# A change to a kernel

A Trainium2 kernel in Tile. Each change is traced through the code before it is run; then its result is given, and at the end why.

## The inputs

From the reference program:

~~~python
D_MODEL = 1024
BATCH = 1
SEQ = 512
DEPTH = 1
DEC_BATCH = 1
DEC_SEQ = 64
PAST_LEN = 512
CHUNK = 64
HEAD_DIM = 64
N_HEADS = D_MODEL // HEAD_DIM
RWKV_W = N_HEADS * HEAD_DIM
LORA_W = 64
LORA_A = 64
LORA_G = 128
SHIFT_W = 3 * RWKV_W + LORA_W + LORA_A + LORA_G
GMLP_W = D_MODEL
GMLP_CHUNK = 128
GMLP_GC = 128
GMLP_GROUPS = GMLP_W // GMLP_GC
IN_W = SHIFT_W + 2 * GMLP_W + 2 * D_MODEL
D_FF = -(-8 * D_MODEL // (3 * 256)) * 256
RMS_EPS = 1e-6
GN_EPS = 64e-5
LN_EPS = 1e-5
kernel_name = "rwkv7_gmlp_griffin_merge_stream_step"
_drawn_inputs = setup_inputs
def setup_inputs(seed: int = 0) -> dict:
    key = jax.random.key(seed)
    ks = jax.random.split(key, 32)
    nrm = lambda k, shape, s: jax.random.normal(k, shape, jnp.float32) * s
    L = DEPTH
    return {
        "x_prompt": nrm(ks[0], (BATCH, SEQ, D_MODEL), 1.0),
        "x_sample": nrm(ks[1], (DEC_BATCH, DEC_SEQ, D_MODEL), 1.0),
        "state_shift": nrm(ks[2], (L, DEC_BATCH, 1, SHIFT_W), 1.0),
        "state_wkv": nrm(ks[3], (L, DEC_BATCH, N_HEADS, HEAD_DIM, HEAD_DIM), 0.1),
        "g_pre_mix": 1.0 + nrm(ks[4], (L, D_MODEL), 0.05),
        "w_in": nrm(ks[5], (L, D_MODEL, IN_W), D_MODEL ** -0.5),
        "mu_shift": jax.random.uniform(ks[6], (L, SHIFT_W), jnp.float32),
        "w0": jax.random.uniform(ks[7], (L, RWKV_W), jnp.float32, -4.0, -0.5),
        "w_lora_w": nrm(ks[8], (L, LORA_W, RWKV_W), 0.5 * LORA_W ** -0.5),
        "a0": nrm(ks[9], (L, RWKV_W), 0.1),
        "w_lora_a": nrm(ks[10], (L, LORA_A, RWKV_W), 0.5 * LORA_A ** -0.5),
        "w_lora_g": nrm(ks[11], (L, LORA_G, RWKV_W), LORA_G ** -0.5),
        "k_k": 0.85 + nrm(ks[12], (L, RWKV_W), 0.05),
        "k_a": 1.0 + nrm(ks[13], (L, RWKV_W), 0.05),
        "r_k": nrm(ks[14], (L, N_HEADS, HEAD_DIM), 0.1),
        "gn_g": 1.0 + nrm(ks[15], (L, RWKV_W), 0.05),
        "gn_b": nrm(ks[16], (L, RWKV_W), 0.01),
        "ln_v_g": 1.0 + nrm(ks[17], (L, GMLP_W), 0.05),
        "ln_v_b": nrm(ks[18], (L, GMLP_W), 0.01),
        "w_spatial": nrm(ks[19], (L, GMLP_GROUPS, GMLP_CHUNK, GMLP_CHUNK), GMLP_CHUNK ** -0.5),
        "b_spatial": 1.0 + nrm(ks[20], (L, GMLP_GROUPS, GMLP_CHUNK), 0.05),
        "w_proj_a": nrm(ks[21], (L, RWKV_W, D_MODEL), RWKV_W ** -0.5),
        "w_proj_b": nrm(ks[22], (L, GMLP_W, D_MODEL), GMLP_W ** -0.5),
        "w_o": nrm(ks[23], (L, D_MODEL, D_MODEL), D_MODEL ** -0.5),
        "g_post_mix": 1.0 + nrm(ks[24], (L, D_MODEL), 0.05),
        "g_pre_ffn": 1.0 + nrm(ks[25], (L, D_MODEL), 0.05),
        "w_gate": nrm(ks[26], (L, D_MODEL, D_FF), D_MODEL ** -0.5),
        "w_up": nrm(ks[27], (L, D_MODEL, D_FF), D_MODEL ** -0.5),
        "w_down": nrm(ks[28], (L, D_FF, D_MODEL), D_FF ** -0.5),
        "g_post_ffn": 1.0 + nrm(ks[29], (L, D_MODEL), 0.05),
    }
def setup_inputs(seed=0):
    import zlib
    import numpy as np
    out = dict(_drawn_inputs(seed))
    spreads = {}
    factors = {'gn_g': 3.276, 'gn_b': 27.933, 'ln_v_b': 5.817, 'b_spatial': 2.839}
    for name, (base, spread) in spreads.items():
        noise = np.random.default_rng([zlib.crc32(name.encode()), seed]).standard_normal(out[name].shape)
        drawn = base * np.exp(spread * noise) if base else spread * noise
        out[name] = __import__('jax').numpy.asarray(drawn.astype(out[name].dtype))
    for name, factor in factors.items():
        out[name] = (out[name] * factor).astype(out[name].dtype)
    return out
~~~

## The kernel

This version passes the check below. Parts that the changes do not touch are left out, as marked.

~~~python
import numpy as np
import concourse.bass as bass
from concourse import mybir
F32 = mybir.dt.float32
F32R = mybir.dt.float32r
ACT = mybir.ActivationFunctionType
ALU = mybir.AluOpType
AX = mybir.AxisListType
PSUM = bass.MemoryType.PSUM
P = 128
D = 1024
TS = 64
TP = 512
T = TS + TP
HALF = T // 2
NH = 16
HD = 64
NPAIR = NH // 2
NCH = T // 64
# ... lines 20 to 22 left out
KD = D // P
# ... lines 24 to 28 left out
HPO = 3000
# ... lines 30 to 32 left out
OAE = (0, 0, 0, 0, 0, 0, 0, 0)
FILL = (1, 0, 2, 6, 3, 3, 1, 2)
LAT = {
    "z0": 5.4, "z": 0.85, "n2": 4.9, "n2t": 0.4, "am0": 3.7, "am": 1.6, "tb0": 3.5, "tb": 0.8, "tv0": 4.6, "tv": 1.3, "bo0": 3.5, "bo": 0.4,
    "last": 0.4, "ln": 3.5, "oa": 3.9, "oaj": 0.15, "z1": 18.0, "zz": 1.5, "rs": 2.15, "rb": 2.8, "f": 1.1, "f0": 1.0, "sq": 0.44,
    "M": 5.5, "U": 18.5, "m1": 1.8, "m2": 1.7, "mp": 3.3, "mu": 2.0, "d0": 2.2, "d": 0.5, "e0": 1.5, "e1": 0.4, "y0": 1.0,
# ... lines 39 to 46 stand in the diff
_n = 0
for _name, _w in (
    ("g_pre_mix", 8), ("mu", 26), ("w0", 8), ("a0", 8), ("k_k", 8), ("k_a", 8), ("r_k", 8),
    ("gn_g", 8), ("gn_b", 8), ("g_post_mix", 8), ("g_pre_ffn", 8), ("g_post_ffn", 8), ("shift", 26),
):
# ... lines 52 to 54 left out
SB = 16
# ... lines 56 to 70 left out
def host_layout(a):
# ... lines 72 to 77 left out
    w_in = a["w_in"][0]
# ... lines 79 to 84 left out
    cols = lambda v: np.asarray(v).reshape(-1, P).T
    parts = [a["g_pre_mix"], a["mu_shift"], a["w0"], a["a0"], a["k_k"], a["k_a"], a["r_k"], a["gn_g"], a["gn_b"],
# ... lines 87 to 106 left out
    st = lambda v: np.asarray(v).reshape(NH, HD, HD).transpose(0, 2, 1)[None, None]
# ... lines 108 to 112 left out
class Weave:
    def __init__(self):
        self.now = 0.0
        self.events = {}
        self.items, self.queue, self.cur = [], [], None
    def signal(self, *ev):
        self.events[ev] = self.now
# ... lines 120 to 140 left out
    def convert(self, i=0, **kw):
        if self.queue and not self.queue[i][2]:
            it, raw, _ = self.queue[i]
            self.queue[i][1:] = it[2](raw, **kw), True
    def begin(self):
        if not self.queue:
            return None
        it, w, _ = self.queue.pop(0)
# ... lines 149 to 152 left out
    def run(self, *streams):
        waits = {s: 0.0 for s in streams}
        while waits if streams else True:
            go, first = None, None
            for s in waits:
# ... lines 158 to 161 left out
                if t is not None:
                    first = t if first is None else min(first, t)
# ... lines 164 to 182 left out
            self.now = first
def layer(tc, I, O):
    from contextlib import ExitStack
    nc = tc.nc
    pe, dve, act, pool, sp = nc.tensor, nc.vector, nc.scalar, nc.gpsimd, nc.sync
    f = lambda t: t.bitcast(F32)
    def mk(name, **kw):
# ... lines 190 to 196 stand in the diff
    vec = cp.tile([P, NVEC], F32, name="vec")
    ident = cst[:, C_ID:C_ID + P]
    bones = cst[:, C_ONES:C_ONES + P]
    mask = cst[:, C_MASK:C_MASK + P]
    one = cst[:, C_ONE:C_ONE + 1]
# ... lines 202 to 214 stand in the diff
        for d in rhs.shape[1:]:
            n *= d
        rows = lhsT.shape[0]
        if rhs.dtype == F32R:
            clk.now += 0.011 + n / 2400
        elif rows == P:
            clk.now += max(n, P) / 600
        else:
            clk.now += max(n / 1200, 0.02)
        return pe.matmul(out, lhsT, rhs, **kw)
    def mtrans(out, in_, idn):
        clk.now += 0.1
        return pe.transpose(out, in_, idn)
# ... lines 228 to 231 left out
    def wsplit(rawc, pin=False, own=None):
        raw, cols = rawc
# ... lines 234 to 240 left out
    def wload(src):
        return wsplit(wraw(src))
    def wblock(wsrc, kts=KD):
        return [wload(wsrc[:, k * P:min(k + KD, kts) * P]) for k in range(0, kts, KD)]
    def ahead(todo):
        raws, done = [], {}
        def load():
            if todo:
                key, src, own = todo.pop(0)
                raws.append((key, wraw(src), own))
        def split_next(n=1):
            for _ in range(n):
                if raws:
                    key, raw, own = raws.pop(0)
                    done.setdefault(key, []).append(wsplit(raw, pin=True, own=own and own()))
# ... lines 256 to 274 stand in the diff
        if scale is None:
            act.activation(hi, src, ACT.Copy)
            eng.tensor_tensor(lo, src, f(hi), ALU.subtract)
        else:
            act.activation(hi, src, ACT.Copy, scale=scale)
            dve.scalar_tensor_tensor(lo, src, scale, f(hi), ALU.mult, ALU.subtract)
        return hi, lo
    GRP = [(0, 64)] + [(64 + 128 * n, 128) for n in range(4)]
    def rstd_cols(out, m, sq, starts, s=None, more=None):
        s = ps1("rs") if s is None else s
        n = len(starts)
        for j, t0 in enumerate(starts):
            mmul(s[:, j:j + 1], sq[:, t0:t0 + P], one, start=True, stop=more is None)
            if more is not None:
                mmul(s[:, j:j + 1], more[:, t0:t0 + P], one, start=False, stop=True)
            clk.now += 0.1
        dve.tensor_scalar(m[:, 0:n], s[:, 0:n], 1.0 / D, RMS_EPS, ALU.mult, ALU.add)
        pool.tensor_tensor(out[:, 0:n], m[:, 0:n], mhalf[:, 0:n], ALU.pow)
# ... lines 293 to 302 left out
    EV = [{"hp": p_} for p_ in range(NPAIR)]
    lat = lambda n, p_: LAT.get(f"{n}@{p_}", LAT[n])
    R = {}
    def until(*ev):
        while ev not in clk.events:
            yield True
    def item(need, srcs, body):
# ... lines 310 to 343 stand in the diff
                    for i, (xx, w) in enumerate(((hh, hi), (hl, hi), (hh, lo))):
                        mmul(dst, xx[k][:, t0:t0 + n], w[:, wsl], start=k == 0 and i == 0, stop=k == KD - 1 and i == 2)
                    yield
                yield from until("vn")
                act.activation(R["vn"][j][0:n, qd * 256:(qd + 1) * 256], dst, ACT.Copy)
            clk.signal("gv", qd)
        return item(("A", NPAIR - 1), [I["w_gv"][qd, i] for i in range(2)], body)
    fillers = [(b, j, dst) for b, dst in ((BLK_GA, d_ga), (BLK_GB, d_gb), (BLK_U, d_u)) for j in range(8)]
    for _ in range(F0):
        clk.items.append(spill(*fillers.pop(0)))
    for p_ in range(NPAIR):
        for nm, b in (("k", BLK_K), ("r", BLK_R), ("v", BLK_V)):
            if p_ > 0 or nm == "v":
                clk.items.append(shift_block(nm, b, p_))
        for _ in range(FILL[p_]):
# ... lines 359 to 381 stand in the diff
    act.dma_start(vec, I["vec"])
    x, uh, ul, wf = [], [], [], []
    for k in range(KD):
        t = xp.tile([P, T], F32, name=f"x{k}")
        sp.dma_start(t, I["xT"][:, k, :])
        x.append(t)
# ... lines 388 to 392 left out
    omm = cp.tile([P, 26], F32, name="omm")
    pool.tensor_scalar(omm, VS("mu", 26), -1.0, 1.0, ALU.mult, ALU.add)
    first = cp.tile([P, 26, 2], F32, name="first")
    pool.memset(first, 0.0)
    pool.tensor_tensor(first[:, :, 0], VS("mu", 26), VS("shift", 26), ALU.mult)
# ... lines 398 to 409 left out
    for rows in (slice(0, 64), slice(64, 128)):
        pool.tensor_copy(eye[rows], ident[rows, rows])
    shc = cp.tile([P, 26, 2], F32, name="shc")
# ... lines 413 to 416 left out
    pf = [[ps1("pfw")[:, 0:HALF] for _ in range(2)], [ps1("pfw")[:, 0:HALF], ps1c("pfg")[:, 0:HALF]]]
    sqs = xp.tile([P, T], F32, name="xss")
    for k in range(KD):
        if k == 0:
            act.activation(sqs, x[k], ACT.Square)
            continue
        q = xp.tile([P, T], F32, tag="xsq", bufs=4, name="xsq")
        act.activation(q, x[k], ACT.Square)
        dve.tensor_tensor(sqs, sqs, q, ALU.add)
    r0m = xp.tile([P, 5], F32, name="r0m")
# ... lines 427 to 457 stand in the diff
    dar = lp.tile([P, T], F32R, name="dar")
    act.activation(dwr[0:64], tw[0:64], ACT.Copy)
# ... lines 460 to 466 stand in the diff
    dgh, dgl = split(lp, tg, "dg")
    hh, hl = [], []
    for k in range(KD):
        t = xp.tile([P, T], F32, tag="xsq", bufs=4, name="xn")
        dve.scalar_tensor_tensor(t, x[k], V("g_pre_mix", k), rs0, ALU.mult, ALU.mult)
        a, b = split(hp, t, f"h{k}", eng=(dve, pool)[k % 2])
        hh.append(a)
        hl.append(b)
    x_es.close()
    r2_es, rp2 = mk("rwkv2", side="right")
    r_es, rp = mk("rwkv", side="right")
    e_es, ep = mk("elem")
    fixed = lambda name, *shape: rp.tile([P, *shape], F32, name=name)
    IV = fixed("IV", 10, 64)
# ... lines 481 to 491 stand in the diff
        sp.dma_start(raw, I["w_lora"][hp_].rearrange("p a b -> p (a b)"))
        return raw
    def lora_w(raw, pin=True):
        parts = []
        keep = tc.keep_in_program_order if pin else lambda ins: ins
# ... lines 497 to 503 left out
    def elementwise(E):
        hp_ = E["hp"]
# ... lines 506 to 511 left out
        for dst, w0, xx, b0 in ((sgf, 0, dwr, 0), (ta, 128, dar, 8)):
# ... lines 513 to 518 left out
        act.activation(sgf, sgf, ACT.Identity, scale=0.5, bias=chalf)
        L = ep.tile([P, NCH, 64], F32, tag="L", name="L")
# ... lines 521 to 526 left out
        act.activation(EN, L, ACT.Exp, scale=CDEC)
# ... lines 528 to 530 left out
        q2 = ep.tile([P, T], F32, tag="L", name="q2")
        act.activation(q2, k, ACT.Square, scale=V("k_k", hp_))
        aq = ep.tile([P, T], F32, tag="aq", name="aq")
        act.activation(aq, ta, ACT.Identity, scale=nkk[:, hp_:hp_ + 1], bias=nkk[:, hp_:hp_ + 1])
        act.activation(ta, ta, ACT.Identity, scale=hka[:, hp_:hp_ + 1], bias=omka[:, hp_:hp_ + 1])
        pool.tensor_tensor(aq, aq, k, ALU.mult)
        if hp_ + 1 < NPAIR:
            lraw = lora_raw(hp_ + 1)
# ... lines 539 to 546 stand in the diff
        dve.reciprocal(rn, rn)
        rmul = ep.tile([P, 5, 2, P], F32, tag="rmul", name="rmul")
        pool.tensor_tensor(rmul.rearrange("p j h t -> p (j h) t"), mask.unsqueeze(1).broadcast_to([P, 10, P]), rn.unsqueeze(2).broadcast_to([P, 10, P]), ALU.mult)
        km = ta
        pool.tensor_tensor(km, ta, k, ALU.mult)
# ... lines 552 to 556 left out
        if hp_ > 1:
            yield (("chain", hp_ - 2), 0.0)
        AR = rp.tile([P, 2, T], F32, tag="AR", bufs=2, name="AR")
        BK = ep.tile([P, 2, T], F32, tag="BK", name="BK")
        by_chunk = lambda t: t.rearrange("p (c t) -> p c t", t=64)
        dve.scalar_tensor_tensor(by_chunk(AR[:, 0, :]), k3, V("k_k", hp_), EL[:, :, 0:64], ALU.mult, ALU.mult)
        dve.tensor_tensor(by_chunk(BK[:, 0, :]), aq3, EN, ALU.mult)
# ... lines 564 to 596 stand in the diff
            pool.tensor_tensor(by_chunk(BK[:, x, :]), by_chunk(BK[:, x, :]), EL[:, :, 64:65].broadcast_to([P, NCH, 64]), ALU.mult)
        clk.signal("A", hp_)
        if hp_ > 0:
# ... lines 600 to 616 stand in the diff
            yield LAT["tb"]
        pool.tensor_tensor(by_chunk(AR[:, 0, :]), eye.unsqueeze(1).broadcast_to([P, NCH, 64]), eC.unsqueeze(2).broadcast_to([P, NCH, 64]), ALU.mult)
        clk.signal("tb", hp_)
        if hp_ + 1 < NPAIR:
            lora[hp_ + 1] = lora_w(lraw)
        yield (("v", hp_), lat("tv0", hp_))
        v = E["v"]
# ... lines 624 to 631 left out
        WV = rp.tile([P, 10, HD], F32, tag="WV", name="WV")
        pw = [ps1("wv").rearrange("p (u v) -> p u v", v=HD) for _ in range(2)]
        for c, j, half_ in PLACES:
# ... lines 635 to 638 left out
        E.update(AR=AR, AK=AK, WV=WV, S0=S0)
# ... lines 640 to 649 left out
        for hs in HS:
# ... lines 651 to 657 left out
    def inverse(E):
        hp_, AB, di = E["hp"], E["AB"], d_inv[E["hp"]]
# ... lines 660 to 681 left out
        U = AB.rearrange("p j h t -> p (j h) t")
# ... lines 683 to 686 left out
        pp = ps1("m1")[:, 0:10 * SB].rearrange("p (c t) -> p c t", t=SB)
# ... lines 688 to 690 left out
        act.activation(PT, pp, ACT.Copy, scale=low)
        yield lat("m2", hp_)
        pp = ps1("m2")[:, 0:10 * SB].rearrange("p (c t) -> p c t", t=SB)
# ... lines 694 to 701 left out
        pp = ps1("mp")[:, 0:320].rearrange("p (c t) -> p c t", t=32)
# ... lines 703 to 705 left out
        for _, a1 in blocks:
            act.activation(PT[a1:a1 + 32], pp[a1:a1 + 32], ACT.Copy)
        yield lat("mu", hp_)
        pp = ps1("mu")[:, 0:320].rearrange("p (c t) -> p c t", t=32)
        for u in range(10):
            for _, a1 in blocks:
                mmul(pp[a1:a1 + 32, u], IV[a1:a1 + 32, u, 32:64], PT[a1:a1 + 32, u, :], start=True, stop=True)
        for _, a1 in blocks:
# ... lines 714 to 783 stand in the diff
                dve.tensor_tensor(dst, pc[:, i], add(c), ALU.add)
                if last:
                    sp.dma_start((O["wkv_s"] if c == 0 else O["wkv_p"])[hp_], dst)
            yield LAT["S"]
# ... lines 788 to 796 stand in the diff
    def finish(E):
        hp_, y = E["hp"], E["Y"]
        lh, ll = E["lg"]
        y3 = y.rearrange("p j (h v) -> p (j h) v", v=HD)
        m = rp2.tile([P, 10], F32, tag="gm", name="gm")
        mb = m.unsqueeze(2).broadcast_to([P, 10, HD])
        dve.tensor_reduce(m, y3, AX.X, ALU.add)
        dve.tensor_scalar(m, m, 1.0 / HD, None, ALU.mult)
        dve.tensor_tensor(y3, y3, mb, ALU.subtract)
        q = rp2.tile([P, 10, HD], F32, tag="gq", name="gq")
        act.activation(q, y3, ACT.Square)
        yield LAT["gn1"]
        dve.tensor_reduce(m, q, AX.X, ALU.add)
        dve.tensor_scalar(m, m, 1.0 / HD, GN_EPS, ALU.mult, ALU.add)
        pool.tensor_tensor(m, m, mhalf, ALU.pow)
        yield LAT["gn2"] + (LAT["last"] if hp_ == NPAIR - 1 else 0.0)
# ... lines 813 to 824 stand in the diff
        for hs in HS:
            ps = ps1("g")
            for n, (w, xx) in enumerate(((lh, dgh), (lh, dgl), (ll, dgh))):
                mmul(ps[:, 0:HALF], w, xx[:, hs], start=n == 0, stop=n == 2)
            dve.tensor_tensor(o[:, hs], o[:, hs], ps[:, 0:HALF], ALU.mult)
            yield 0.0
        sp.dma_start(d_oa[hp_], o)
# ... lines 832 to 835 left out
        for p_ in range(NPAIR):
# ... lines 837 to 850 left out
        for p_ in range(NPAIR):
# ... lines 852 to 854 left out
        for p_ in range(NPAIR):
# ... lines 856 to 858 left out
        for p_ in range(NPAIR):
# ... lines 860 to 905 left out
        for vn, (_, n) in zip(R["vn"], GRP):
# ... lines 907 to 927 left out
    def gate_in(src, tag="gin"):
# ... lines 929 to 965 left out
    last_w = lambda k0: lambda: [R["op"].tile([P, min(KD, NFF - k0) * P], F32R, name=f"w{k0}{n}") for n in "hl"]
    todo += [(("w_down", j), I["w_down"][j][:, k0 * P:min(k0 + KD, NFF) * P], last_w(k0) if j == 6 else None) for j in range(8) for k0 in range(0, NFF, KD)]
    psh = lambda name: psum.tile([P, 512], F32, tag="h", bufs=6, name=name)[:, 0:HALF]
    def whole(name, wb, xs, kts, step=None, ps=None, ks=None):
        ps = [psh(name) for _ in range(2)] if ps is None else ps
        for k in range(kts) if ks is None else ks:
            while len(xs[0]) <= k:
# ... lines 973 to 979 stand in the diff
        dst = psum.tile([P, 512], F32, tag="h", bufs=6, name=name)[:, 0:(cut, T - cut)[h]]
        for k in range(kts):
            while not ready(k):
# ... lines 983 to 989 stand in the diff
        wb = lambda j: ws.setdefault((name, j), [])
        for j in range(8 - nlast):
            ps = yield from whole("po", wb(j), xs, kts, lambda: step(j, 0))
            for h in range(2):
                evac(j, ps[h], HS[h])
# ... lines 995 to 1000 left out
    CUT = 320
    ENDS = ((0, 128, 192), (320, 448))
    def square_sum(q, acc, src, first, hs, eng=dve):
# ... lines 1004 to 1012 left out
        rstd_cols(r, m, acc, starts, more=more)
        yield LAT["rb"]
        b = ps1("rb")
        for j, t0 in enumerate(starts):
# ... lines 1017 to 1025 left out
    def norm1(h):
        hs = HS[h]
# ... lines 1028 to 1045 left out
        hs = HS[h]
# ... lines 1047 to 1054 left out
    def swiglu(j, pgu, ts, pin=False):
# ... lines 1056 to 1059 left out
        for h, (pg, _) in pgu.items():
# ... lines 1061 to 1065 left out
        for h, (_, pu) in pgu.items():
# ... lines 1067 to 1097 left out
        hs = (slice(0, CUT), slice(CUT, T))[h]
# ... lines 1099 to 1102 left out
        for j0, j1, eng in ((0, 2, pool), (2, 4, pool), (4, 6, dve), (6, 8, dve)):
# ... lines 1104 to 1107 left out
    def behind(ws, split_next):
# ... lines 1109 to 1111 left out
        ps_es, psum = mk("ps2", space=PSUM)
# ... lines 1113 to 1147 left out
        for j in range(8):
            if j < 3:
                xt.append(slot(4 + j))
            elif j < 5:
                xt.append(R["mp"].tile([P, D], F32, tag=("bias", "wsT")[j - 3], bufs=1, name="xt"))
            elif j < 7:
                xt.append(mixed("xt", bufs=2))
            else:
                xt.append(R["fp"].tile([P, T], F32, name="xt"))
# ... lines 1157 to 1160 left out
        for j in range(NF):
            for x, n in zip(ds, "hl"):
                x.append(R["dp0"].tile([P, T], F32R, name=f"d{j}{n}"))
# ... lines 1164 to 1193 left out
        R["xw"] = op.tile([P, 8, T], F32, name="xw")
        for j in range(8):
            sp.dma_start(R["xw"][:, j, :], d_x1[j])
        yield from normed_product("pd", ws, "w_down", lambda j, h: split_next(1 - h), ds, NFF, 2, evac3, CUT)
    def behind_split(started):
        ws, load, split_next = started
        split_next()
        load()
        return ws, split_next
# ... lines 1203 to 1210 stand in the diff
                ln_all(), norm3(0), norm3(1))
    R["o"].close()
    R["d0"].close()
    R["d"].close()
    w_es.close()
    c_es.close()
    ps_es.close()
def kernel(**inputs):
# ... lines 1219 to 1223 left out
    I = {k[3:]: nc.dram_tensor(k, v.shape, mybir.dt.from_np(v.dtype), kind="ExternalInput").ap() for k, v in arrays.items()}
# ... lines 1225 to 1229 left out
~~~

## The check

Each version is built for the chip and then run in the instruction-level simulator with its race detector on. The run must end, and the outputs must be finite and agree with the reference within bounds. A version can fail by a data race, a semaphore race, a deadlock, NaN or inf, wrong values, a read of memory that it has not written, or a refusal by the build. The simulator fills memory that was never written with NaN and refuses most reads of bytes that still belong to an earlier tile. Tile gives a tile its slot at its first write; tiles of one tag take their slots in the order in which the code first writes them, while other ready work may be reordered; a deadlock over slots is found when the kernel is built.

## Change 1, to the kernel above

~~~diff
--- before.py
+++ after.py
@@ -39,8 +39,6 @@
     "ch0": 3.0, "S": 1.6, "y": 0.5, "gn1": 4.0, "gn2": 6.0, "to": 3.5, "to1": 0.45, "g": 1.8,
     "am0@0": 6.4, "am0@1": 5.6, "n2@0": 1.4, "tb0@1": 2.9, "M@0": 3.4,
 }
-OFF = 224
-ZOFF = 448
 BLK_R, BLK_K, BLK_V, BLK_DW, BLK_DG = 0, 8, 16, 24, 25
 BLK_U, BLK_GV, BLK_GA, BLK_GB = 26, 34, 42, 50
 VEC = {}
@@ -190,7 +188,7 @@
         es = ExitStack()
         return es, es.enter_context(tc.tile_pool(name=name, bufs=1, **kw))
     ps_es, psum = mk("ps", space=PSUM)
-    nb = {"d": 2, "a": 3}
+    nb = {"a": 4}
     c_es, cp = mk("const")
     w_es, wp = mk("weights")
     cst = cp.tile([P, C_X0], F32, name="cst")
@@ -202,13 +200,10 @@
     low = cst[:, C_LOW:C_LOW + 1]
     V = lambda n, j=0: vec[:, VEC[n] + j:VEC[n] + j + 1]
     VS = lambda n, k: vec[:, VEC[n]:VEC[n] + k]
-    ps2 = lambda name: psum.tile([P, 1024], F32, tag="d", bufs=nb["d"], name=name)
+    psd = lambda name: psum.tile([P, 512], F32, tag="d", bufs=3, name=name)
     ps1 = lambda name: psum.tile([P, 512], F32, tag="a", bufs=nb["a"], name=name)
     ps1c = lambda name: psum.tile([P, 512], F32, tag="pc", bufs=1, name=name)
-    flat = lambda ps: ps[:, OFF:OFF + T]
-    zflat = lambda ps: ps[:, ZOFF:ZOFF + T]
     HS = (slice(0, HALF), slice(HALF, T))
-    HALVES = ((OFF, OFF + HALF, 0, HALF), (512, 512 + HALF, HALF, T))
     clk = Weave()
     def mmul(out, lhsT, rhs, **kw):
         n = 1
@@ -256,19 +251,12 @@
                     load()
         load()
         return done, load, split_next
-    def mm(ps, wb, xh, xl, k, kts, halves=(0, 1), outs=None, cut=HALF):
+    def mm(outs, wb, xh, xl, k, kts, halves=(0, 1), cut=HALF):
         hi, lo = wb[k // KD]
         ws = slice((k % KD) * P, (k % KD + 1) * P)
         for n, (w, x) in enumerate(((hi, xh), (hi, xl), (lo, xh))):
             for h in halves:
-                o0, o1, _, _ = HALVES[h]
-                dst = ps[:, o0:o1] if outs is None else outs[h]
-                mmul(dst, w[:, ws], x[k][:, h * cut:(cut, T)[h]], start=k == 0 and n == 0, stop=k == kts - 1 and n == 2)
-    def dense(ps, wsrc, xh, xl, kts=KD):
-        for k0 in range(0, kts, KD):
-            wb = wload(wsrc[:, k0 * P:min(k0 + KD, kts) * P])
-            for k in range(k0, min(k0 + KD, kts)):
-                mm(ps, {k0 // KD: wb}, xh, xl, k, kts)
+                mmul(outs[h], w[:, ws], x[k][:, h * cut:(cut, T)[h]], start=k == 0 and n == 0, stop=k == kts - 1 and n == 2)
     def split(p, src, name, scale=None, eng=dve):
         hi = p.tile([P, T], F32R, tag=name + "h", bufs=1, name=name + "h")
         lo = p.tile([P, T], F32R, tag=name + "l", bufs=1, name=name + "l")
@@ -310,34 +298,44 @@
         return (need, lambda: [wraw(src) for src in srcs], lambda raws, pin=True: [wsplit(r, pin=pin) for r in raws], body)
     def project(blk, done, need=None, after=None):
         def body(ws):
-            ps = ps2("pj")
-            for k in range(KD):
-                for h in range(2):
-                    mm(ps, ws, hh, hl, k, KD, halves=(h,))
+            held = []
+            for h in range(2):
+                ps = psd("pj")[:, 0:HALF]
+                for k in range(KD):
+                    mm({h: ps}, ws, hh, hl, k, KD, halves=(h,))
                     yield
-            while after is not None and after not in clk.events:
-                yield True
-            done(ps)
+                held.append((h, ps))
+                while h == 1 and after is not None and after not in clk.events:
+                    yield True
+                while held and (after is None or after in clk.events):
+                    done(*held.pop(0))
         return item(need, [I["w_in"][blk]], body)
     def shift_block(name, base, p_):
-        def done(ps):
-            EV[p_][name] = shifted(base + p_, name, ps=ps)
-            clk.signal(name, p_)
+        take = []
+        def done(h, ps):
+            if h == 0:
+                take.append(Shifted(base + p_, name))
+            EV[p_][name] = take[0](h, ps)
+            if h == 1:
+                clk.signal(name, p_)
         after = ("elem", p_ - 1) if p_ > 0 else None
         return project(base + p_, done, need=("A", p_ - 1) if p_ > 0 else None, after=after)
     def spill(base, j, dst, need=None):
-        def done(ps):
-            st = wp.tile([P, T], F32, tag="st", bufs=2, name="st")
+        st = []
+        def done(h, ps):
+            if h == 0:
+                st.append(wp.tile([P, T], F32, tag="st", bufs=2, name="st"))
             if base != BLK_U:
-                act.activation(st, flat(ps), ACT.Tanh, scale=0.5)
+                act.activation(st[0][:, HS[h]], ps, ACT.Tanh, scale=0.5)
             else:
-                act.activation(st, flat(ps), ACT.Copy)
-            sp.dma_start(dst[j], st)
+                act.activation(st[0][:, HS[h]], ps, ACT.Copy)
+            if h == 1:
+                sp.dma_start(dst[j], st[0])
         return project(base + j, done, need)
     def gv_quarter(qd):
         def body(ws):
             for j, (t0, n) in enumerate(GRP):
-                dst = ps2("gv")[0:n, 0:256]
+                dst = psd("gv")[0:n, 0:256]
                 for k in range(KD):
                     hi, lo = ws[k // 4]
                     wsl = slice((k % 4) * 256, (k % 4) * 256 + 256)
@@ -359,23 +357,27 @@
             clk.items.append(spill(*fillers.pop(0)))
     clk.items += [gv_quarter(qd) for qd in range(4)]
     clk.items += [spill(*x_, need=("chain", NPAIR - 1)) for x_ in fillers]
-    def shifted(blk, tag, pieces=None, ps=None, tp=None):
-        tp = ep if tp is None else tp
-        o = tp.tile([P, T], F32, tag=tag, name=tag)
-        q = tp.tile([P, T + 1], F32, tag="q", name="q")
-        if pieces is None:
-            src = flat(ps)
-            act.activation(shc[:, blk, :], ps[:, OFF + TS - 1:OFF + T:T - TS], ACT.Copy)
-        else:
-            src = o
-            for ps, hs in pieces:
+    class Shifted:
+        def __init__(self, blk, tag, tp=None, scale=False):
+            self.blk, self.tag, self.tp, self.scale = blk, tag, tp, scale
+        def __call__(self, h, ps):
+            blk, hs = self.blk, HS[h]
+            if h == 0:
+                tp = ep if self.tp is None else self.tp
+                self.o = tp.tile([P, T], F32, tag=self.tag, name=self.tag)
+                self.q = tp.tile([P, T + 1], F32, tag="q", name="q")
+            o, q = self.o, self.q
+            if self.scale:
                 dve.tensor_tensor(o[:, hs], ps, rs0[:, hs], ALU.mult)
-            act.activation(shc[:, blk, :], o[:, TS - 1:T:T - TS], ACT.Copy)
-        act.activation(q[:, 1:T + 1], src, ACT.Copy, scale=V("mu", blk))
-        act.activation(q[:, 0:TS + 1:TS], first[:, blk, :], ACT.Copy)
-        with tc.high_priority(HPO):
-            dve.scalar_tensor_tensor(o, src, omm[:, blk:blk + 1], q[:, 0:T], ALU.mult, ALU.add)
-        return o
+                ps = o[:, hs]
+            e = (TS, HALF)[h]
+            act.activation(shc[:, blk, h:h + 1], ps[:, e - 1:e], ACT.Copy)
+            act.activation(q[:, hs.start + 1:hs.stop + 1], ps, ACT.Copy, scale=V("mu", blk))
+            if h == 0:
+                act.activation(q[:, 0:TS + 1:TS], first[:, blk, :], ACT.Copy)
+            with tc.high_priority(HPO):
+                dve.scalar_tensor_tensor(o[:, hs], ps, omm[:, blk:blk + 1], q[:, hs], ALU.mult, ALU.add)
+            return o
     h_es, hp = mk("hpool", side="right")
     l_es, lp = mk("lora", side="right")
     x_es, xp = mk("xpool")
@@ -427,31 +429,39 @@
     r0 = xp.tile([P, 5], F32, name="r0")
     rs0 = cp.tile([P, T], F32, name="rs0")
     with tc.manual_schedule(engines={mybir.EngineType.PE}):
-        rb = ps2("rb")
-        pk = ps2("pk")
+        pk = [psd("pk")[:, 0:HALF]]
+        rb = [psd("rb"), ps1("rb")]
         for i, k in [(i, k) for i in range(2) for k in range(4)] + [(i, k) for k in range(4, KD) for i in range(2)]:
             if (i, k) == (0, KD - 1):
                 with tc.high_priority():
-                    rstd_cols(r0, r0m, sqs, [t0 for t0, _ in GRP], rb)
-            mm(None, wf[i], uh, ul, k, KD, outs=pf[i])
-        for k in range(1):
-            mm(pk, wf[2], uh, ul, k, KD)
+                    rstd_cols(r0, r0m, sqs, [t0 for t0, _ in GRP], rb[0])
+            mm(pf[i], wf[i], uh, ul, k, KD)
+        for k in range(2):
+            mm(pk, wf[2], uh, ul, k, KD, halves=(0,))
         with tc.high_priority():
             for j, (t0, n) in enumerate(GRP):
-                pe.matmul(rb[:, ZOFF + t0:ZOFF + t0 + n], r0[0:n, j:j + 1].broadcast_to([n, P]), ident[0:n, 0:n], start=True, stop=True)
-            act.activation(rs0, zflat(rb), ACT.Copy)
-        for k in range(1, KD):
-            mm(pk, wf[2], uh, ul, k, KD)
+                dst = rb[0][:, 64 + t0:64 + t0 + n] if j < 3 else rb[1][:, (j - 3) * P:(j - 2) * P]
+                pe.matmul(dst, r0[0:n, j:j + 1].broadcast_to([n, P]), ident[0:n, 0:n], start=True, stop=True)
+            act.activation(rs0[:, 0:320], rb[0][:, 64:384], ACT.Copy)
+            act.activation(rs0[:, 320:T], rb[1][:, 0:T - 320], ACT.Copy)
         kr = []
-        for ps in (pk, None):
-            if ps is None:
-                ps = ps2("pr")
-                dense(ps, I["w_in"][BLK_R], uh, ul)
+        for h in range(4):
+            if h == 2:
+                wr = wblock(I["w_in"][BLK_R])
+            if h == 0:
+                kr.append(wp.tile([P, T], F32, tag="st", bufs=2, name="st"))
+                ps, w = pk, wf[2]
+            else:
+                ps, w = [psd("pk")[:, 0:HALF]] * 2, wf[2] if h < 2 else wr
+            if h == 2:
+                kr.append(wp.tile([P, T], F32, tag="st", bufs=2, name="st"))
+            for k in range(2 if h == 0 else 0, KD):
+                mm(ps, w, uh, ul, k, KD, halves=(h % 2,))
+            if h == 3:
                 clk.prepare()
-            st = wp.tile([P, T], F32, tag="st", bufs=2, name="st")
-            act.activation(st, flat(ps), ACT.Copy)
-            kr.append(st)
-    xw = shifted(BLK_DW, "r", list(zip(pf[0], HS)), tp=xp)
+            act.activation(kr[-1][:, HS[h % 2]], ps[0], ACT.Copy)
+    take = Shifted(BLK_DW, "r", xp, True)
+    xw = [take(h, pf[0][h]) for h in range(2)][1]
     tw = xp.tile([P, T], F32, name="tw")
     act.activation(tw[0:64], xw[0:64], ACT.Tanh)
     dwr = lp.tile([P, T], F32R, name="dwr")
@@ -460,7 +470,8 @@
     dve.tensor_tensor(dwr[64:128], tw[0:64], f(dwr[0:64]), ALU.subtract)
     act.activation(dar[64:128], xw[64:128], ACT.Copy)
     dve.tensor_tensor(dar[0:64], xw[64:128], f(dar[64:128]), ALU.subtract)
-    xg = shifted(BLK_DG, "v", list(zip(pf[1], HS)), tp=xp)
+    take = Shifted(BLK_DG, "v", xp, True)
+    xg = [take(h, pf[1][h]) for h in range(2)][1]
     tg = xp.tile([P, T], F32, name="tg")
     act.activation(tg, xg, ACT.Tanh, scale=0.5)
     dve.tensor_scalar(tg, tg, 0.5, 0.5, ALU.mult, ALU.add)
@@ -481,11 +492,14 @@
     IT = fixed("IT", 10, 64)
     pool.memset(IV, 0.0)
     S = fixed("S", NCH + 1, HD)
-    pool.memset(S[:, 1, :], 0.0)
-    START = [min(j * P, T - P) for j in range(5)]
-    PLACES = [(START[j] // 64 + half_, j, half_) for j in range(5) for half_ in range(2)]
+    TD = fixed("TD", NCH, P)
+    pool.memset(TD, 0.0)
+    START, START2 = [min(j * P, T - P) for j in range(5)], [0, 128, 192, 320, 448]
+    PLACES, PLACES2 = [[(st[j] // 64 + half_, j, half_) for j in range(5) for half_ in range(2)] for st in (START, START2)]
     CHUNKS = [(c, j, half_) for c, j, half_ in PLACES if (j, half_) != (4, 0)]
     PLACE = {c: (j, half_) for c, j, half_ in CHUNKS}
+    PLACE2 = {c: (j, half_) for c, j, half_ in PLACES2 if (j, half_) != (2, 0)}
+    CROSS = [(c, c // 4) for i in range(4) for c in ((i, 4 + i) if i % 2 == 0 else (4 + i, i))] + [(8, 2)]
     HR = (slice(0, 64), slice(64, 128))
     def lora_raw(hp_):
         raw = lp.tile([P, 3 * P], F32, tag="lraw", bufs=1, name="lraw")
@@ -539,8 +553,7 @@
         yield (("k", hp_), lat("n2", hp_))
         s = ps1("n2")[:, 0:10].rearrange("p (j h) -> p j h", h=2)
         for j in range(5):
-            t0 = min(j * P, T - P)
-            mmul(s[:, j, :], q2[:, t0:t0 + P], bones[:, 0:P:64], start=True, stop=True)
+            mmul(s[:, j, :], q2[:, START2[j]:START2[j] + P], bones[:, 0:P:64], start=True, stop=True)
         clk.now += LAT["n2t"]
         rn = rp.tile([P, 10], F32, tag="rn", bufs=2, name="rn")
         dve.tensor_scalar(rn, s.rearrange("p j h -> p (j h)"), 1e-24, None, ALU.max)
@@ -564,33 +577,39 @@
         dve.tensor_tensor(by_chunk(BK[:, 1, :]), km3, EN, ALU.mult)
         dve.tensor_tensor(by_chunk(AR[:, 1, :]), r3, EL[:, :, 1:65], ALU.mult)
         yield lat("am0", hp_)
-        AB = rp.tile([P, 5, 2, P], F32, tag="AB", bufs=2, name="AB")
+        AB = rp.tile([P, 5, 2, 192], F32, tag="AB", bufs=2, name="AB")
         AK = rp.tile([P, 5, 2, P], F32, tag="AK", bufs=2, name="AK")
-        mul = (rmul, mask.unsqueeze(1).broadcast_to([P, 4, P]))
+        E["AB"] = AB
+        maskb = mask.unsqueeze(1).broadcast_to([P, 4, P])
         inner = lambda pm, rows_, rows, x, c: mmul(pm[rows_].rearrange("p (a t) -> p a t", t=64), BK[rows, x, c * 64:(c + 1) * 64], AR[rows, :, c * 64:(c + 1) * 64], start=True, stop=True)
-        for x, dst in enumerate((AB, AK)):
-            pm = [ps1("am").rearrange("p (j t) -> p j t", t=P) for _ in range(2)]
-            for c, j, half_ in PLACES[:8]:
-                for h, rows in enumerate(HR):
-                    inner(pm[h][:, j], HR[half_], rows, x, c)
-            for h in range(2):
-                dve.tensor_tensor(dst[:, 0:4, h, :], pm[h], rmul[:, 0:4, h, :] if x == 0 else mul[1], ALU.mult)
-            yield LAT["am"]
-        pm = [ps1("am").rearrange("p (j t) -> p j t", t=P) for _ in range(2)]
-        for c, j, half_ in PLACES[8:]:
+        banks = lambda: [ps1("am").rearrange("p (j t) -> p j t", t=P) for _ in range(2)]
+        pm = banks()
+        for c, j, half_ in PLACES2[:8]:
+            for h, rows in enumerate(HR):
+                inner(pm[h][:, j], HR[half_], rows, 0, c)
+        pn = banks()
+        for c, j, half_ in PLACES2[8:]:
             for x in range(2):
                 for h, rows in enumerate(HR):
-                    inner(pm[h][:, x], HR[half_], rows, x, c)
+                    inner(pn[h][:, x], HR[half_], rows, x, c)
         for h in range(2):
-            dve.tensor_tensor(AB[:, 4, h, :], pm[h][:, 0], rmul[:, 4, h, :], ALU.mult)
-        E["AB"] = AB
+            dve.tensor_tensor(AB[:, 0:4, h, 0:P], pm[h], rmul[:, 0:4, h, :], ALU.mult)
+        for h in range(2):
+            dve.tensor_tensor(AB[:, 4, h, 0:P], pn[h][:, 0], rmul[:, 4, h, :], ALU.mult)
         di = d_inv[hp_]
         for h in range(2):
             for b in range(64 // SB):
                 r0_ = 64 * h + SB * b
                 sp.dma_start(di[0, h, b].rearrange("u s t -> s u t"), AB[r0_:r0_ + SB].rearrange("p j h t -> p (j h) t")[:, :, SB * b:SB * b + SB])
         for h in range(2):
-            dve.tensor_tensor(AK[:, 4, h, :], pm[h][:, 1], mask, ALU.mult)
+            dve.tensor_tensor(AK[:, 4, h, :], pn[h][:, 1], mask, ALU.mult)
+        yield LAT["am"]
+        pm = banks()
+        for c, j, half_ in PLACES[:8]:
+            for h, rows in enumerate(HR):
+                inner(pm[h][:, j], HR[half_], rows, 1, c)
+        for h in range(2):
+            dve.tensor_tensor(AK[:, 0:4, h, :], pm[h], maskb, ALU.mult)
         eC = rp.tile([P, NCH], F32, tag="eC", bufs=2, name="eC")
         pool.tensor_copy(eC.unsqueeze(2), EL[:, :, 64:65])
         for x in range(2):
@@ -600,17 +619,18 @@
             yield (("wide", hp_ - 1), 0.0)
         yield lat("tb0", hp_)
         by_token = lambda n: rp.tile([P, 5, P], F32, tag=n, name=n)
-        At, Bt, Kt, Vt = [by_token(n) for n in ("At", "Bt", "Kt", "Vt")]
-        E.update(At=At, Bt=Bt, Kt=Kt, Vt=Vt)
+        At, Kt, Vt = [by_token(n) for n in ("At", "Kt", "Vt")]
+        E.update(At=At, Kt=Kt, Vt=Vt)
         rest = ps1("tr").rearrange("p (j v) -> p j v", v=P)
-        for i, (dst, src) in enumerate(((Bt, BK[:, 0, :]), (At, AR[:, 0, :]), (Kt, BK[:, 1, :]))):
+        for i, (dst, src) in enumerate(((AB, BK[:, 0, :]), (At, AR[:, 0, :]), (Kt, BK[:, 1, :]))):
             pt = ps1("tb").rearrange("p (j v) -> p j v", v=P)
             for j in range(5):
-                mtrans(pt[:, j] if j < 4 else rest[:, i], src[:, START[j]:START[j] + P], ident)
+                t0 = (START, START2)[i == 0][j]
+                mtrans(pt[:, j] if j < 4 else rest[:, i], src[:, t0:t0 + P], ident)
             if i == 0:
-                by_head = lambda t: t.rearrange("p j (h v) -> p (j h) v", v=HD)
                 for j0, j1, ps in ((0, 4, pt), (4, 5, rest[:, 0:1])):
-                    dve.tensor_tensor(by_head(dst[:, j0:j1]), by_head(ps), rn[:, 2 * j0:2 * j1].unsqueeze(2).broadcast_to([P, 2 * (j1 - j0), HD]), ALU.mult)
+                    u = slice(2 * j0, 2 * j1)
+                    dve.tensor_tensor(dst.rearrange("p j h t -> p (j h) t")[:, u, P:], ps.rearrange("p j (h v) -> p (j h) v", v=HD), rn[:, u].unsqueeze(2).broadcast_to([P, 2 * (j1 - j0), HD]), ALU.mult)
             else:
                 act.activation(dst[:, 0:4], pt, ACT.Copy)
                 act.activation(dst[:, 4], rest[:, i], ACT.Copy)
@@ -714,70 +734,69 @@
             act.activation(IT[a1:a1 + 32, :, 0:32], pp[a1:a1 + 32], ACT.Copy)
         yield (("tb", hp_), 0.0)
         yield lat("d0", hp_)
-        Bt, At, Kt, Vt, AR, AK, WV = (E[n] for n in ("Bt", "At", "Kt", "Vt", "AR", "AK", "WV"))
-        Bu = Bt.rearrange("p j (h v) -> p (j h) v", v=HD)
-        for u0, u1 in ((0, 4), (4, 8), (8, 10)):
-            pp = ps1("d").rearrange("p (u t) -> p u t", t=P)
-            for u in range(u0, u1):
-                for rows in HR:
-                    mmul(pp[rows, u - u0, 0:64], IT[rows, u, :], Bu[rows, u, :], start=True, stop=True)
-                for rows in HR:
-                    mmul(pp[rows, u - u0, 64:P], IT[rows, u, :], U[rows, u, 64:P], start=True, stop=True)
-            act.activation(U[:, u0:u1], pp[:, 0:u1 - u0], ACT.Copy)
-            yield LAT["d"]
-        yield LAT["e0"]
+        At, Kt, Vt, AR, AK, WV = (E[n] for n in ("At", "Kt", "Vt", "AR", "AK", "WV"))
+        pp = [ps1("d").rearrange("p (u t) -> p u t", t=P) for _ in range(3)]
+        for c, b in CROSS:
+            (j2, half2), (j, half_) = PLACE2[c], PLACE[c]
+            for h in range(2):
+                mmul(pp[b][HR[half_], 2 * (j % 2) + h], IT[HR[half2], 2 * j2 + h, :], AB[HR[half2], j2, h, 64:192], start=True, stop=True)
+        for b, rows, j0, j1 in ((0, slice(0, P), 0, 2), (1, slice(0, P), 2, 4), (2, HR[1], 4, 5)):
+            act.activation(AB[rows, j0:j1, :, 0:P].rearrange("p j h t -> p (j h) t"), pp[b][rows, 0:2 * (j1 - j0)], ACT.Copy)
+        yield (("values", hp_), LAT["e0"])
+        if hp_ > 0:
+            yield (("chain", hp_ - 1), 0.0)
         pe_ = [ps1("e").rearrange("p (j a t) -> p j a t", a=2, t=64) for _ in range(2)]
-        by_place = AR.rearrange("p a (c t) -> p c a t", t=64)
-        step = lambda ps, j, half_, h: mmul(ps[HR[h]].rearrange("p a t -> p (a t)"), At[HR[half_], j, HR[h]], AB[HR[half_], j, h, :], start=True, stop=True)
+        pq = [ps1("c") for _ in range(2)]
+        step = lambda ps, j, half_, h, **kw: mmul(ps[HR[h]].rearrange("p a t -> p (a t)"), At[HR[half_], j, HR[h]], AB[HR[half_], j, h, 0:P], stop=True, **kw)
         for j in range(4):
             for half_ in range(2):
                 for h in range(2):
-                    step(pe_[half_][:, j], j, half_, h)
+                    step(pe_[half_][:, j], j, half_, h, start=True)
+        for n in range(2):
+            for c, j, half_ in CHUNKS:
+                for h in range(2):
+                    w, x = (Kt[HR[half_], j, HR[h]], Vt[HR[half_], j, HR[h]]) if n == 0 else (AB[HR[half_], j, h, 64:P], WV[HR[half_], 2 * j + h, :])
+                    mmul(pq[half_][HR[h], j * HD:(j + 1) * HD], w, x, start=n == 0 and j == 0, stop=n == 1, skip_group_check=True)
+        pe8 = pq[1][:, 5 * HD:5 * HD + P].rearrange("p (j a t) -> p j a t", a=2, t=64)
+        for h in range(2):
+            step(pe8[:, 0], 4, 1, h, start=False, skip_group_check=True)
+        E["C"] = C = rp.tile([P, 2, 5, HD], F32, tag="C", name="C")
+        by_place = AR.rearrange("p a (c t) -> p c a t", t=64)
+        parts = [(pe_[0], slice(0, 8, 2)), (pe_[1], slice(1, 8, 2)), (pe8, slice(8, 9))]
+        for ps, cs in parts:
+            for rows in HR:
+                dve.tensor_tensor(TD[rows, cs, rows], ps[rows, :, 1, :], by_place[rows, cs, 0, :], ALU.add)
         for half_ in range(2):
-            dst = by_place[:, half_:8:2]
-            dve.tensor_tensor(dst, pe_[half_], dst, ALU.add)
-        yield (("values", hp_), 0.0)
-        yield LAT["e1"]
-        if hp_ > 0:
-            yield (("chain", hp_ - 1), 0.0)
-        E["C"] = C = rp.tile([P, 2, 5, HD], F32, tag="C", name="C")
-        pq = [ps1("c")[:, 0:320].rearrange("p (j v) -> p j v", v=HD) for _ in range(2)]
-        for n in range(2):
-            for i, (c, j, half_) in enumerate(CHUNKS):
-                for h in range(2):
-                    w, x = (Kt[HR[half_], j, HR[h]], Vt[HR[half_], j, HR[h]]) if n == 0 else (AB[HR[half_], j, h, 0:64], WV[HR[half_], 2 * j + h, :])
-                    mmul(pq[half_][HR[h], j], w, x, start=n == 0 and j == 0, stop=n == 1, skip_group_check=True)
-        for half_ in range(2):
-            act.activation(C[:, half_, 0:4 + half_], pq[half_][:, 0:4 + half_], ACT.Copy)
-        pe8 = ps1("e").rearrange("p (j a t) -> p j a t", a=2, t=64)
-        for h in range(2):
-            step(pe8[:, 0], 4, 1, h)
-        dve.tensor_tensor(by_place[:, 8:9], pe8[:, 0:1], by_place[:, 8:9], ALU.add)
+            n = 4 + half_
+            act.activation(C[:, half_, 0:n], pq[half_][:, 0:n * HD].rearrange("p (j v) -> p j v", v=HD), ACT.Copy)
+        for ps, cs in parts:
+            dve.tensor_tensor(by_place[:, cs, 1, :], ps[:, :, 0, :], by_place[:, cs, 1, :], ALU.add)
         clk.signal("inv", hp_)
         yield LAT["y0"]
         Y = rp2.tile([P, 5, P], F32, tag="Y", bufs=2, name="Y")
-        for j0, j1 in ((0, 4), (4, 5)):
-            py = ps1("y").rearrange("p (u v) -> p u v", v=HD)
-            for n in range(2):
-                for c, j, half_ in PLACES[2 * j0:2 * j1]:
-                    for h in range(2):
-                        rows, u = HR[half_], 2 * j + h
-                        w, x = (AK[rows, j, h, 64:P], Vt[rows, j, HR[h]]) if n == 0 else (AB[rows, j, h, 64:P], WV[rows, u, :])
-                        mmul(py[rows, u - 2 * j0], w, x, start=n == 0 and (j, h) == (j0, 0), stop=n == 1, skip_group_check=True)
-            act.activation(Y[:, j0:j1].rearrange("p j (h v) -> p (j h) v", v=HD), py[:, 0:2 * (j1 - j0)], ACT.Copy)
-            yield LAT["d"]
+        py = [ps1("y").rearrange("p (u v) -> p u v", v=HD) for _ in range(3)]
+        order = [x for c, b in CROSS for x in ([(c, b, *PLACE2[c])] + ([(3, 1, 2, 0)] if c == 3 else []))]
+        for n in range(2):
+            begun = set()
+            for c, b, j2, half2 in order:
+                j, half_ = PLACE[c]
+                rows = HR[half_]
+                for h in range(2):
+                    w, x = (AK[rows, j, h, 64:P], Vt[rows, j, HR[h]]) if n == 0 else (AB[rows, j, h, 0:64], WV[rows, 2 * j + h, :])
+                    mmul(py[b][HR[half2], 2 * (j2 % 2) + h], w, x, start=n == 0 and (b, half2) not in begun, stop=n == 1, skip_group_check=True)
+                    begun.add((b, half2))
+        for b, j0, j1 in ((0, 0, 2), (1, 2, 4), (2, 4, 5)):
+            act.activation(Y[:, j0:j1].rearrange("p j (h v) -> p (j h) v", v=HD), py[b][:, 0:2 * (j1 - j0)], ACT.Copy)
         E["Y"] = Y
         clk.signal("wide", hp_)
     def chain(E):
         AR, C, S0, hp_ = (E[n] for n in ("AR", "C", "S0", "hp"))
         add = lambda c: C[:, PLACE[c][1], PLACE[c][0], :]
         state = lambda c: S0 if c == 0 else add(1) if c == 2 else S[:, c, :]
-        cols = lambda c: slice(c * 64, (c + 1) * 64)
         for n, cs in enumerate([(2, 0)] + [(c,) for c in range(3, NCH)]):
             pc = ps1c("pc").rearrange("p (i v) -> p i v", v=HD)
             for i, c in enumerate(cs):
-                for rows in HR:
-                    mmul(pc[rows, i], AR[rows, 0, cols(c)], state(c)[rows], start=i == 0, stop=True, skip_group_check=True)
+                mmul(pc[:, i], TD[:, c, :], state(c), start=True, stop=True)
             for i, c in enumerate(cs):
                 last = c in (0, NCH - 1)
                 dst = rp.tile([P, HD], F32, tag="So", bufs=2, name="So") if last else S[:, c + 1, :]
@@ -788,9 +807,9 @@
         yield (("wide", hp_), LAT["y"])
         Y = E["Y"]
         py = [ps1("py")[:, 0:320].rearrange("p (j v) -> p j v", v=HD) for _ in range(2)]
-        for c, j, half_ in PLACES:
+        for c, j, half_ in PLACES2:
             for h, rows in enumerate(HR):
-                mmul(py[h][HR[half_], j], AR[rows, 1, cols(c)], state(c)[rows], start=True, stop=True, skip_group_check=True)
+                mmul(py[h][HR[half_], j], AR[rows, 1, c * 64:(c + 1) * 64], state(c)[rows], start=True, stop=True, skip_group_check=True)
         for h in range(2):
             dve.tensor_tensor(Y[:, :, HR[h]], py[h], Y[:, :, HR[h]], ALU.add)
         clk.signal("chain", hp_)
@@ -813,12 +832,11 @@
         dve.tensor_tensor(y3, y3, mb, ALU.mult)
         yield LAT["to"]
         o = rp2.tile([P, 5 * P], F32, tag="gq", name="oo")[:, 0:T]
-        for j0, j1 in ((0, 4), (4, 5)):
+        for js, t0, t1 in (((0, 2, 1, 3), 0, START2[4]), ((4,), START2[4], T)):
             pt = ps1("to")
-            for j in range(j0, j1):
-                mtrans(pt[:, (j - j0) * P:(j - j0 + 1) * P], y[:, j, :], ident)
-            ts = slice(j0 * P, min(j1 * P, T))
-            act.activation(o[:, ts], pt[:, P * (j1 - j0) - ts.stop + ts.start:P * (j1 - j0)], ACT.Identity, scale=V("gn_g", hp_), bias=V("gn_b", hp_))
+            for j in js:
+                mtrans(pt[:, START2[j] - t0:START2[j] - t0 + P], y[:, j, :], ident)
+            act.activation(o[:, t0:t1], pt[:, 0:t1 - t0], ACT.Identity, scale=V("gn_g", hp_), bias=V("gn_b", hp_))
             yield LAT["to1"]
         dve.tensor_tensor(o, o, E["bonus"], ALU.add)
         yield LAT["g"]
@@ -973,7 +991,7 @@
                 yield True
             if step is not None and k % KD == 0:
                 step()
-            mm(None, wb, xs[0], xs[1], k, kts, outs=ps)
+            mm(ps, wb, xs[0], xs[1], k, kts)
             yield
         return ps
     def half_product(name, wb, xs, kts, h, step=None, ready=lambda k: True, cut=HALF):
@@ -983,7 +1001,7 @@
                 yield True
             if step is not None and k % KD == 0:
                 step()
-            mm(None, wb, xs[0], xs[1], k, kts, halves=(h,), outs={h: dst}, cut=cut)
+            mm({h: dst}, wb, xs[0], xs[1], k, kts, halves=(h,), cut=cut)
             yield
         return dst
     def normed_product(ev, ws, name, step, xs, kts, nlast, evac, cut=HALF):
@@ -1203,8 +1221,9 @@
     clk.items.append((("chain", NPAIR - 1), lambda: ahead(todo), behind_split, lambda started: behind(*started)))
     with tc.manual_schedule(engines={mybir.EngineType.PE}):
         lora = {0: lora_w(lora_raw(0), pin=False)}
-        EV[0]["k"] = shifted(BLK_K, "k", [(kr[0], slice(0, T))])
-        EV[0]["r"] = shifted(BLK_R, "r", [(kr[1], slice(0, T))])
+        for nm, b, x_ in (("k", BLK_K, kr[0]), ("r", BLK_R, kr[1])):
+            take = Shifted(b, nm, scale=True)
+            EV[0][nm] = [take(h, x_[:, HS[h]]) for h in range(2)][1]
         clk.signal("k", 0)
         clk.signal("r", 0)
         clk.run(chain_all(), fin_all(), inv_all(), elem_all(), norm1(0), norm1(1), norm2(0), norm2(1), hidden(), oa_all(), ob_all(),
~~~

### Trace

1. The diff, hunk by hunk.
- Constants: `OFF` and `ZOFF` go.
- PSUM: `nb` becomes `{"a": 4}`; `ps2` (two banks, tag d, 2 slots) becomes `psd` (one bank, tag d, 3 slots); `flat`, `zflat` and `HALVES` go.
- `mm` takes `outs`; `dense` goes.
- `project`, `shift_block` and `spill` work by halves; `gv_quarter` takes `psd`; `shifted` becomes the class `Shifted`.
- Prologue: `pk`, `rb` and `kr` use the new banks.
- Fixed tiles: the memset of `S[:, 1, :]` goes; `TD`, `START2`, `PLACES2`, `PLACE2` and `CROSS` arrive.
- Elementwise: `n2` by START2, `AB` 192 wide, `Bt` stored in `AB[..., 128:192]`.
- Inverse: `pp[b]`, `TD`, and `py` of three banks.
- Chain, finish and the last two hunks follow the new layout.

2. PSUM space. Before: d 2x2 + a 3 + pc 1 = 8 banks. After: d 3 + a 4 + pc 1 = 8. The Trainium skill gives 8 banks of 2 KiB per partition, so it fits exactly.

3. Prologue slots. Tag a holds `pf` x3 (one more in pc) and then `rb[1]`, which makes 4. Tag d holds `pk` and `rb[0]`, then one more for h=1. Are the `rb` columns consistent? j=0..2 write 64+0..64, 64+64..192 and 64+192..320, so 64:384, which is what the first copy reads. j=3,4 write 0:256 of `rb[1]`, and T-320 = 256 is read. These agree. `rstd_cols` uses columns 0:5 of `rb[0]`, evacuated through `m` to `r0`, which the broadcast matmuls read, so the order is a data dependency.

4. `kr` loop. h=0 continues `pk` from k=2 after k=0,1 in the prefix; start was set at k=0, stop comes at k=7. h=1 takes k=0..7 of `wf[2]` for the other half. h=2 and h=3 use `wr`. With `[psd(...)] * 2`, `outs[h]` resolves for either half. `HS[h % 2]` covers 0:288 and 288:576.

5. `Shifted`. h=0 writes q[1:289] and then q[0] and q[64]; reads q[0:288]. h=1 writes q[289:577] and reads q[288:576]; q[288] was written in the first half. The shc columns are 63 and 287 for the two calls: e = TS = 64 gives column 63, and e = HALF = 288 gives column 287 within the second half, which is token 575. Both match the removed strided read (63 and 575).

6. Does `project` stall on bank d? h=0 may be held until `after`; h=1 takes another slot and there are three. At most two are held by one item, so this alone does not exhaust the tag.

7. Tag a holding. Does `rest` in the tb stage, kept across `yield LAT["tb"]`, meet the stage with `pe_` x2 and `pq` x2 (all 4 slots)? Elementwise of pair p yields on `(("wide", hp_ - 1), 0.0)` before `rest`, and inverse of pair p waits for `("tb", hp_)`. So inverse p-1 has finished its y stage and inverse p has not reached e. The pair of waits keeps them apart.

8. Placement tables. START = [0,128,256,384,448], so PLACE is: 0 (0,0), 1 (0,1), 2 (1,0), 3 (1,1), 4 (2,0), 5 (2,1), 6 (3,0), 7 (3,1), 8 (4,1). START2 = [0,128,192,320,448] gives chunk pairs 0,1 | 2,3 | 3,4 | 5,6 | 7,8. Dropping (2,0), PLACE2 is: 0 (0,0), 1 (0,1), 2 (1,0), 3 (1,1), 4 (2,1), 5 (3,0), 6 (3,1), 7 (4,0), 8 (4,1).

9. `CROSS`: i=0 gives 0,4; i=1 gives 5,1; i=2 gives 2,6; i=3 gives 7,3; then (8,2). The bank is c//4, so chunk 7 carries b=1.

10. First use of `CROSS`, the `pp[b]` matmuls. The output goes to `pp[b][HR[half_], 2 * (j % 2) + h]` with PLACE. Chunk 7: j=3, half 1, bank 1, index 2+h. Chunk 8: j=4, half 1, bank 2, index h. Copies read banks 0 and 1 whole over both halves, and bank 2 on `HR[1]` only. Banks 0 and 1 receive chunks 0..3 and 4..7, so every read byte is written. The copy overwrites `AB[..., 0:P]` after the matmuls read 64:192, and the shared tile orders that.

11. Second use, `py`. `order` expands to (c,b,j2,half2): (0,0,0,0) (4,1,2,1) (5,1,3,0) (1,0,0,1) (2,0,1,0) (6,1,3,1) (7,1,4,0) (3,0,1,1) (3,1,2,0) (8,2,4,1). The output is `py[b][HR[half2], 2 * (j2 % 2) + h]`. Chunk 7: j2=4, 4%2=0, so `py[1]`, partitions 0:64, index h. Chunk 3's extra copy: j2=2, 2%2=0, also `py[1]`, partitions 0:64, index h. Both land on the same place and accumulate, since (1, 0) is already in `begun`.

12. Is partitions 0:64 of `py[2]` written by anything? Only (8,2,4,1) has b=2, and half2=1 is partitions 64:128. The copy is `act.activation(Y[:, j0:j1]..., py[b][:, 0:2 * (j1 - j0)], ACT.Copy)` with b=2, j0=4, j1=5. It reads all 128 partitions, columns 0:128. Partitions 0:64 of this tile were never written. By then tag a's four slots have been used by `pe_`, `pq`, `pp` and others, so those bytes still belong to an earlier tile. This occurs in pair 0 on every schedule. Even if allowed, chunk 7's and chunk 3's outputs would be wrong.

13. The removed memset. Who writes `S[:, 1, :]`? In `chain`, `dst` is `S[:, c + 1, :]` for c=2..7, so indices 3..8; c=0 and c=8 go to `So`. `state(1)` is `S[:, 1, :]`, since c is neither 0 nor 2. The y loop over PLACES2 includes chunk 1, and `mmul(py[h][HR[half_], j], AR[rows, 1, ...], state(c)[rows], ...)` reads it. No printed line writes index 1 any more. This is a second unwritten read, later than step 12, because chain's y stage waits for `("wide", hp_)`.

14. `TD`. The memset zeroes the off-diagonal blocks; each write covers `TD[rows, cs, rows]`, so K=128 sums add only zeros across heads. Chunks 0,2,4,6 then 1,3,5,7 then 8 cover all nine. Single buffering is guarded by the `("chain", hp_ - 1)` yield and by tile dependencies.

15. `pq[1]`: j*64 for half 1 covers columns 0:320, then `pe8` takes 320:448. It uses start=False after n=0, j=0 cleared the bank's bits on each quadrant, so its columns overwrite; columns are disjoint from C. The Trainium skill states this idiom.

16. `finish`: order (0,2,1,3) writes j=2 at 192:320 before j=1 at 128:256, so chunk 3's columns come last from j=1's copy, which receives (3,0,1,1). That covers 0:448, then j=4 covers 448:576. It closes.

17. Weighing. The first fault met is the copy of `py[2]`, whose lower 64 partitions no matmul of that tile writes. It is certain and comes in pair 0. `S[:, 1, :]` read without a writer follows in the same pair and has the same nature. Wrong values would come behind these. The forecast is that the run stops at a read of memory not written or still holding another tile's data. NaN is the nearest alternative.

Verdict before the run: it reads memory that it has not written, or goes out of bounds (chance of passing: 3 in 100).

### Result

The version read memory that it had not written, or went out of bounds.

~~~text
RuntimeError: Attempt to read data for psum tensor y_1636 (id: 69) accessed memory that's potentially conflicting with
  - am_1609 (line 204, 
~~~

## Trying a fix

Steps 11 to 13 found both faults. In the cut message, `y_1636` is `py[2]`; its unwritten half still belongs to `am_1609`. The `order` line must take its bank from `PLACE2`, leaving `CROSS` right for `pp`; the memset of `S[:, 1, :]` must return.

~~~diff
--- before.py
+++ after.py
@@ -493,4 +493,5 @@
     pool.memset(IV, 0.0)
     S = fixed("S", NCH + 1, HD)
+    pool.memset(S[:, 1, :], 0.0)
     TD = fixed("TD", NCH, P)
     pool.memset(TD, 0.0)
@@ -776,5 +777,5 @@
         Y = rp2.tile([P, 5, P], F32, tag="Y", bufs=2, name="Y")
         py = [ps1("y").rearrange("p (u v) -> p u v", v=HD) for _ in range(3)]
-        order = [x for c, b in CROSS for x in ([(c, b, *PLACE2[c])] + ([(3, 1, 2, 0)] if c == 3 else []))]
+        order = [x for c, _ in CROSS for x in ([(c, PLACE2[c][0] // 2, *PLACE2[c])] + ([(3, 1, 2, 0)] if c == 3 else []))]
         for n in range(2):
             begun = set()
~~~

Chunk 7 has `j2` 4, so it moves to `py[2]`, partitions 0:64, and chunk 3's copy stays alone in `py[1]`. Every range that the copies read is then written. Both writers of `py[2]` read partitions 64:128, so no second row tile enters that bank, and the count stays at three. The memset supplies the zero state of chunk 1. Some risk remains of a later fault in unprinted code, but the printed layouts agree. Chance of passing: 88 in 100.

The patched version passed the check.

The pass bears out both hunks together; neither was tested alone, and the patched version was not run on a chip. The new bank cures the placement: chunk 7 gets its own half of the third tile, and no matmul is added. The memset gives chunk 1 its zero state again, undoing one line of the change. The crossed layout is kept whole, and `pp`, which goes by `PLACE`, needs no mending.

## Why change 1 failed

The deciding rule is the check's: most reads of bytes that still belong to an earlier tile are refused, this copy's among them. Before the change one table, `PLACES`, gave both the rows and the bank of `py`, and its last two entries filled both halves of the tile copied for j = 4.

The second fault is a read of bytes that the tile `S` never writes: in the simulator they hold NaN or still belong to an earlier tile, and the read is refused. The removed memset was what gave `state(1)` a value.

A chip would give wrong values (not run): it would take leftover PSUM words for chunk 7's share of `Y`.

The trace in hindsight. Steps 9 to 12 decided the first fault and step 13 the second. One statement of step 12 is false. Step 12 says "chunk 7's and chunk 3's outputs would be wrong"; through this fault only chunk 7's would be. Chunk 3 also stands cleanly at (1, 1) in `py[0]`, and `finish` writes j = 1 after j = 2, so columns 192:256 come from the clean copy, as the order given in step 16 shows. The failing run settles the first fault met. No run shows step 13's missing memset alone; the patched version has the line back. Step 13 rests on printed lines only; left-out lines were not seen.

To carry over. When a change reuses an order or bank table made for one placement with a second placement, recompute each entry's bank under the second, and check that every partition the evacuating copy reads has a writer in that tile.
